# A change to a kernel

A Trainium2 kernel in Tile. Each change is traced through the code before it is run; then its result is given, and at the end why.

## The inputs

From the reference program:

~~~python
D_MODEL = 1024
BATCH = 1
SEQ = 256
DEPTH = 2
GRID_W = 64
CTX_LEN = 256
N_HEADS_A = 4
HEAD_DIM_A = 64
V_DIM_A = 2 * HEAD_DIM_A
ATTN_WIDTH = N_HEADS_A * V_DIM_A
SSM_WIDTH = D_MODEL // 2
SSM_GROUP = 16
SSM_GROUPS = SSM_WIDTH // SSM_GROUP
SSM_STATE = 64
D_FF = 4 * D_MODEL
Q_COLS = N_HEADS_A * 2 * HEAD_DIM_A
K_COLS = N_HEADS_A * 2 * HEAD_DIM_A
V_COLS = ATTN_WIDTH
U_COLS = SSM_WIDTH
G_COLS = 2 * D_MODEL
IN_SPLITS = (Q_COLS, Q_COLS + K_COLS, Q_COLS + K_COLS + V_COLS, Q_COLS + K_COLS + V_COLS + U_COLS)
IN_COLS = Q_COLS + K_COLS + V_COLS + U_COLS + G_COLS
Q_BLOCK = 128
ROPE_BASE = 10000.0
ROPE_AXIS_DIM = HEAD_DIM_A // 2
N_FREQ = ROPE_AXIS_DIM // 2
NORM_EPS = 1e-6
kernel_name = "hybrid_diffattn_s5_dit_trunk"
_drawn_inputs = setup_inputs
def setup_inputs(seed: int = 0) -> dict:
    key = jax.random.key(seed)
    ks = iter(jax.random.split(key, 40))
    def nrm(shape, std):
        return jax.random.normal(next(ks), shape, jnp.float32) * std
    D, G, P, Hg = D_MODEL, SSM_GROUPS, SSM_STATE, SSM_GROUP
    log_lo, log_hi = math.log(1e-3), math.log(1e-1)
    return {
        "x": nrm((BATCH, SEQ, D), 1.0),
        "c": nrm((BATCH, D), 1.0),
        "ctx": nrm((BATCH, CTX_LEN, D), 1.0),
        "c_ctx": nrm((D,), 1.0),
        "ada_w": nrm((DEPTH, D, 6 * D), 0.5 * D ** -0.5),
        "ada_b": nrm((DEPTH, 6 * D), 0.02),
        "norm_g": 1.0 + nrm((DEPTH, 4, D), 0.02),
        "w_in": nrm((DEPTH, D, IN_COLS), D ** -0.5),
        "gate_b": nrm((DEPTH, G_COLS), 0.02),
        "lam_qk": nrm((DEPTH, 4, HEAD_DIM_A), 0.1),
        "subln_g": 1.0 + nrm((DEPTH, V_DIM_A), 0.02),
        "w_br_a": nrm((DEPTH, ATTN_WIDTH, D), ATTN_WIDTH ** -0.5),
        "ssm_a_re": -0.5 * jnp.exp(nrm((DEPTH, 2, G, P), 0.05)),
        "ssm_a_im": jnp.pi * jnp.arange(P, dtype=jnp.float32) + nrm((DEPTH, 2, G, P), 0.01),
        "ssm_b_re": nrm((DEPTH, 2, G, P, Hg), (2 * Hg) ** -0.5),
        "ssm_b_im": nrm((DEPTH, 2, G, P, Hg), (2 * Hg) ** -0.5),
        "ssm_c_re": nrm((DEPTH, 2, G, Hg, P), (2 * P) ** -0.5),
        "ssm_c_im": nrm((DEPTH, 2, G, Hg, P), (2 * P) ** -0.5),
        "ssm_log_dt": log_lo + (log_hi - log_lo) * jax.random.uniform(next(ks), (DEPTH, 2, G), jnp.float32),
        "ssm_d": nrm((DEPTH, SSM_WIDTH), 0.5),
        "w_glu": nrm((DEPTH, SSM_WIDTH, SSM_WIDTH), SSM_WIDTH ** -0.5),
        "b_glu": nrm((DEPTH, SSM_WIDTH), 0.02),
        "w_br_s": nrm((DEPTH, SSM_WIDTH, D), SSM_WIDTH ** -0.5),
        "w_out": nrm((DEPTH, D, D), D ** -0.5),
        "w_mlp1": nrm((DEPTH, D, D_FF), D ** -0.5),
        "b_mlp1": nrm((DEPTH, D_FF), 0.02),
        "w_mlp2": nrm((DEPTH, D_FF, D), D_FF ** -0.5),
        "b_mlp2": nrm((DEPTH, D), 0.02),
    }
def setup_inputs(seed=0):
    import zlib
    import numpy as np
    out = dict(_drawn_inputs(seed))
    spreads = {}
    factors = {'norm_g': 3.332,
     'gate_b': 8.0,
     'lam_qk': 3.576,
     'subln_g': 6.556,
     'ssm_a_re': 200.0,
     'ssm_a_im': 23.504,
     'ssm_b_re': 131.056,
     'ssm_b_im': 123.104,
     'ssm_c_re': 131.616,
     'ssm_c_im': 126.752,
     'ssm_log_dt': 81.392,
     'w_glu': 3.566,
     'b_glu': 45.636,
     'b_mlp1': 6.52,
     'b_mlp2': 29.528}
    for name, (base, spread) in spreads.items():
        noise = np.random.default_rng([zlib.crc32(name.encode()), seed]).standard_normal(out[name].shape)
        drawn = base * np.exp(spread * noise) if base else spread * noise
        out[name] = jnp.asarray(drawn.astype(out[name].dtype))
    for name, factor in factors.items():
        out[name] = (out[name] * factor).astype(out[name].dtype)
    return out
~~~

## The kernel

This version passes the check below. Parts that the changes do not touch are left out, as marked.

~~~python
import math
from contextlib import ExitStack, nullcontext
import numpy as np
import concourse.bass as bass
import concourse.tile as tile
from concourse import mybir
F32 = mybir.dt.float32
F32R = mybir.dt.float32r
BF = mybir.dt.bfloat16
I32 = mybir.dt.int32
AF = mybir.ActivationFunctionType
OP = mybir.AluOpType
AX = mybir.AxisListType
D = 1024
DEPTH = 2
GRID_W = 64
NTOK = 256
NH = 4
NG = 32
HG = 16
NSTATE = 64
T = 8
NCH = NTOK // T
EPS = 1e-6
NUNIT = 114
U_U, U_K, U_V, U_Q, U_GA, U_GLU, U_GS, U_OUT, U_MLP = 0, 4, 8, 12, 16, 28, 30, 42, 50
V_GATE, V_B1, V_BGLU, V_D, V_SUB, NVEC = 0, 16, 48, 52, 56, 57
MAGIC = 12582912.0
HP = 0
TL = True
AJ = [13, 13]
SJ = [13, 13]
PM = [6, 0, 0, 0, 4]
AV = [(0, 0, 1, 2), (0, 0, 0, 1)]
KS = [3, 3]
LOT = 1
XNE = [1, 1]
VK = [(0, 0, 0, 0), (0, 0, 2, 2)]
VQ = [(2, 2, 2, 2), (2, 2, 2, 2)]
PK = [2, 2]
SN = [24, 32]
PAB = [3, 2]
LOP = [(0, U_U + i) for i in range(4)]
def trunk(tc, I, out):
    nc = tc.nc
    ctx = ExitStack()
    with ctx:
        P = lambda name, bufs, **k: ctx.enter_context(tc.tile_pool(name=name, bufs=bufs, **k))
        const = P("const", 1)
        act = P("act", 15)
        rawp = P("raw", 4)
        wp = P("w", 4)
        xp = P("xp", 3)
        mid = P("mid", 7)
        rowp = P("row", 1)
        small = P("small", 6)
        scn = P("scn", 2)
        perl = P("perl", 2)
        chk = P("chk", 1)
        dram = P("dram", 1, space=bass.MemoryType.DRAM)
        pa_ = P("pa", PAB[0], space=bass.MemoryType.PSUM)
        pd_ = P("pd", 1, space=bass.MemoryType.PSUM)
        pb_ = P("pb", PAB[1], space=bass.MemoryType.PSUM)
        pc_ = P("pc", 2, space=bass.MemoryType.PSUM)
        V, A, G, PE, S = nc.vector, nc.scalar, nc.gpsimd, nc.tensor, nc.sync
        def shaped(t, shape):
            n = 1
            for s in shape:
                n *= s
            v = t[:, :n]
            if len(shape) == 1:
                return v
            names = "abcde"[:len(shape)]
            return v.rearrange("p (" + " ".join(names) + ") -> p " + " ".join(names),
                               **{c: s for c, s in zip(names, shape)})
        def slot(shape, dt=F32, name="a"):
            return shaped(act.tile([128, 2048], dt, name=name, tag="a"), shape)
        def m2(n=512, dt=F32, name="m"):
            return mid.tile([128, 512], dt, name=name, tag="m")[:, :n]
        def xtile(name="x"):
            return xp.tile([128, 1024], F32, name=name, tag="x")
        def bank(name="mm"):
            return pa_.tile([128, 512], F32, name=name, tag="mm")
        def bbank(name="bb"):
            return pb_.tile([128, 512], F32, name=name, tag="bb")
        def tbank(name="tr"):
            return pc_.tile([128, 512], F32, name=name, tag="tr")
        def hp(n):
            return tc.high_priority(offset=n) if n else nullcontext()
        def f(ap):
            return ap.bitcast(F32)
        def split(hi, lo, src, eng=V):
            A.activation(hi, src, AF.Copy)
            eng.tensor_tensor(lo, src, f(hi), op=OP.subtract)
        def mm3(ps, sh, sl, mh, ml, first, last):
            PE.matmul(ps, sh, mh, start=first, stop=False)
            PE.matmul(ps, sh, ml, start=False, stop=False)
            PE.matmul(ps, sl, mh, start=False, stop=last)
        order = []
        for L in range(DEPTH):
            order += [(L, i) for i in range(U_U, U_V)] + [(L, i) for i in range(U_Q, U_GA)]
            order += [(L, i) for i in range(U_V, U_Q)]
# ... lines 103 to 115 left out
            order[mo:] = [(L, i) for i in seq]
        inact = {(L, U_OUT + i) for L in range(DEPTH) for i in (0, 1, 2, 3)}
        inact |= {(L, U_MLP + 8 * g + 4 + kp) for L in range(DEPTH) for g in (6, 7) for kp in range(2)}
        ready = {}
        pos = [0]
        def prefetch(n):
            while pos[0] < len(order) and len(ready) < n:
                L, i = order[pos[0]]
                pos[0] += 1
                with hp(HP):
                    raw = rawp.tile([128, 1024], F32, name="raw", tag="raw")
                    S.dma_start(out=raw, in_=I["wts"][L, i])
                    if (L, i) in inact:
                        both = slot([2, 1024], F32R, name="wact")
                        hi, lo = both[:, 0], both[:, 1]
                    else:
                        hi = wp.tile([128, 1024], F32R, name="whi", tag="whi")
                        lo = wp.tile([128, 1024], F32R, name="wlo", tag="wlo")
                    split(hi, lo, raw, G if (L, i) in LOP else V)
                ready[L, i] = (hi, lo)
        def unit(L, i, ahead=2):
            prefetch(1)
            assert (L, i) in ready, ((L, i), list(ready))
            u = ready.pop((L, i))
            prefetch(ahead)
            return u
        def uview(u, a):
            return [t.rearrange("p (a c) -> p a c", a=a) for t in u]
        cc = const.tile([128, 8, 2], F32, name="cc")
        S.dma_start(out=cc, in_=I["cc"])
        ident = const.tile([128, 128], F32, name="ident")
        rope = const.tile([128, 2, 256], F32, name="rope")
        vecs = [perl.tile([128, NVEC], F32, name="vec") for L in range(DEPTH)]
        junk = const.tile([128, 512], BF, name="junk")
        def sumsq(src, ss):
            A.activation(junk[:, :src.shape[-1]], src, AF.Square, accum_out=ss)
        def rsq(v, n):
            R = small.tile([128, 6, 4], F32, name="rsq")
# ... lines 154 to 167 left out
        def rms2(srcs):
            ss = small.tile([128, 4], F32, name="ss", tag="ss")
            sumsq(srcs[0], ss[:, 0:1])
            V.tensor_scalar(ss[:, 2:3], ss[:, 0:1], 1.0 / D, EPS, op0=OP.mult, op1=OP.add)
            sumsq(srcs[1], ss[:, 1:2])
            V.scalar_tensor_tensor(ss[:, 3:4], ss[:, 1:2], 1.0 / D, ss[:, 2:3], op0=OP.mult, op1=OP.add)
            return rsq(ss[:, 3:4], 1)
        cs = const.tile([128, 8, 32], F32, name="cs")
        V.memset(cs, 0.0)
        th = small.tile([128, 8, 2], F32, name="thc")
        A.activation(th, cc, AF.Tanh, scale=0.5)
        V.tensor_scalar(th, th, 0.5, 0.5, op0=OP.mult, op1=OP.add)
        V.tensor_tensor(cs[:, :, 0:2], cc, th, op=OP.mult)
        mods, ggd = {}, {}
        def rowld(L, g):
            ab = m2(name="ab")
            gr = m2(name="gr")
            S.dma_start(out=ab, in_=I["adab"][L, :, g])
            S.dma_start(out=gr, in_=I["grow"][L, :, g])
            return ab, gr
        def ada_gen(L, g):
            ps = pd_.tile([128, 512], F32, name="ada")
            ab = None
            if (L, g) == (0, 0):
                ab, gr = rowld(L, g)
            for k in range(8):
                if (L, g) == (0, 0) and k < 6:
                    full = slot([2, 1024], name="adaw")
                    S.dma_start(out=full.rearrange("p j c -> p (j c)"), in_=I["ada_w"][L, k * 128:(k + 1) * 128, 0:2048])
                for jp in range(2):
                    if (L, g) == (0, 0) and k < 6:
                        raw = full[:, jp]
                    else:
                        raw = rawp.tile([128, 1024], F32, name="raw", tag="raw")
                        S.dma_start(out=raw, in_=I["ada_w"][L, k * 128:(k + 1) * 128,
                                                           g * 2048 + jp * 1024:g * 2048 + (jp + 1) * 1024])
                    for jj in range(2):
                        j = 2 * jp + jj
                        PE.matmul(ps[32 * j:32 * j + 32, :], cs[:, k, :], raw[:, jj * 512:(jj + 1) * 512],
                                  start=(k == 0), stop=(k == 7))
                yield
            if ab is None:
                ab, gr = rowld(L, g)
            R = rowp.tile([128, 512], F32, name="row", tag="row")
            V.tensor_tensor(R, ps, ab, op=OP.add)
            lo, hi = slice(0, 64), slice(64, 128)
            if g == 0:
                V.scalar_tensor_tensor(R[hi], R[hi], 1.0, gr[hi], op0=OP.add, op1=OP.mult)
            elif g == 1:
                V.tensor_tensor(R[lo], R[lo], gr[lo], op=OP.mult)
            else:
                V.scalar_tensor_tensor(R[lo], R[lo], 1.0, gr[lo], op0=OP.add, op1=OP.mult)
                V.tensor_tensor(R[hi], R[hi], gr[hi], op=OP.mult)
            pt = ps
            for cb in range(4):
                PE.transpose(pt[:, cb * 128:(cb + 1) * 128], R[:, cb * 128:(cb + 1) * 128], ident)
            mt = perl.tile([128, 4, 4, 2], F32, name=f"mod{g}")
            V.tensor_copy(mt, pt.rearrange("p (cb j w) -> p j cb w", cb=4, j=4)[:, :, :, 0:2])
            mods[L, g] = mt.rearrange("p j cb v -> p (j cb) v")
            if g:
                dd = dram.tile([2, 1024], F32, name=f"ggd{L}_{g}")
                j0 = 0 if g == 1 else 2
                for j in range(2):
                    r = 32 * (j0 + j)
                    S.dma_start(out=dd[:, j * 512:(j + 1) * 512], in_=R[r:r + 2])
                ggd[L, g] = dd
            yield
        def gate_rep(L, which, vs):
            gg = slot([2, 1024], name="gg")
            d = ggd[L, 1 + which]
            nv = len(vs)
            S.dma_start(out=gg[:, 0:nv].rearrange("p v c -> p (v c)"),
                        in_=d[0:nv].rearrange("v c -> (v c)")[None, :].to_broadcast([128, nv * 1024]))
            return gg
        ssmt = {}
        def vt(n, eng, o, a, b, op):
            eng.tensor_tensor(o, a, b, op=op)
        def ssm_params(L):
# ... lines 246 to 251 left out
            def new():
                cnt[0] += 1
                return q[:, cnt[0] - 1]
            def ts(o, a, s1, s2, o0, o1):
                V.tensor_scalar(o, a, s1, s2, op0=o0, op1=o1)
            def stt(o, a, s, b, o0, o1):
                V.scalar_tensor_tensor(o, a, s, b, op0=o0, op1=o1)
            def tt(o, a, b, op):
                V.tensor_tensor(o, a, b, op=op)
            MU, AD, SU = OP.mult, OP.add, OP.subtract
# ... lines 262 to 264 left out
            def exp_(x, e, em1):
# ... lines 266 to 275 left out
                stt(e, t3, 1.0, s, AD, MU)
                if em1 is not None:
                    tt(t4, t3, s, MU)
                    ts(em1, s, -1.0, None, AD, OP.bypass)
# ... lines 280 to 286 left out
            exp_(a, ea, em1)
            yield
            c1 = 6.28125
            c2 = float(np.round((2 * math.pi - c1) * 2 ** 21) / 2 ** 21)
            c3 = 2 * math.pi - c1 - c2
            ts(t0, phi, 1.0 / (2 * math.pi), MAGIC, MU, AD)
# ... lines 293 to 308 left out
            stt(cm, sn, -2.0, sn, MU, MU)
            yield
            Lri = tb[:, 960:1536].rearrange("p (r k g) -> p r k g", r=2, k=9)
            Lr, Li = Lri[:, 0], Lri[:, 1]
# ... lines 313 to 332 left out
            for n in (1, 2, 4):
# ... lines 334 to 338 left out
                yr, yi = Lr[:, n + 1:2 * n + 1], Li[:, n + 1:2 * n + 1]
                tt(w, xr, br, MU)
                tt(w2, xi, bi, MU)
                tt(yr, w, w2, SU)
                tt(w, xr, bi, MU)
                tt(w2, xi, br, MU)
                tt(yi, w, w2, AD)
# ... lines 346 to 351 left out
            ar = perl.tile([128, 2, 2, 32], F32, name="ar")
# ... lines 353 to 359 left out
            ssmt[L]["et"] = [dram.tile([128, 8, 2, 128], F32, name=f"et{L}_{c}") for c in range(4)]
            ssmt[L]["cl"] = [dram.tile([128, 8, 2, 128], F32, name=f"cl{L}_{c}") for c in range(4)]
            ssmt[L]["kd"] = dram.tile([16, 32, 240], F32, name=f"kd{L}")
            yield
        def cmul(o, pr, pi, br, bi, n, engs, sign, shape):
            t = xtile("cm").rearrange("p (g s h) -> p g s h", g=shape[0], s=shape[1])
            e1, e2, e3 = engs
            e1.tensor_tensor(o, pr, br, op=OP.mult)
            e2.tensor_tensor(t, pi, bi, op=OP.mult)
            e3.tensor_tensor(o, o, t, op=sign)
        def ssm_chunk(L, c):
# ... lines 371 to 373 left out
            b2 = chk.tile([128, 2, 9, 16], F32, name="b2")
            b3 = chk.tile([128, 2, 8, 16], F32, name="b3")
            V.memset(b2[:, :, 8], 0.0)
            sh = [128, 8, 16]
            def bcast(a):
                return a[:, g8][:, :, None].to_broadcast(sh)
            t = m2(128, name="t").rearrange("p (g h) -> p g h", g=8)
            wr, wi, lr, li = (bcast(z[n]) for n in ("wr", "wi", "lr", "li"))
# ... lines 382 to 394 left out
            E = slot([2, 8, 128], name="E")
            pcg = z["pc"][:, :, :, g8]
            full = [128, 8, 8, 16]
            def pw(r, rev):
                a = pcg[:, r]
                if rev:
                    a = a[:, ::-1]
                return a.rearrange("p s g -> p g s")[:, :, :, None].to_broadcast(full)
            def hb(a):
                return a[:, :, None, :].to_broadcast(full)
            Ev = E.rearrange("p r g (s h) -> p r g s h", s=8)
            cmul(Ev[:, 0], pw(0, True), pw(1, True), hb(b3[:, 0]), hb(b3[:, 1]), 0, (V, V, V), OP.add, (8, 8))
            yield
            cmul(Ev[:, 1], pw(0, True), pw(1, True), hb(b3[:, 1]), hb(b3[:, 0]), 0, (G, G, V), OP.subtract, (8, 8))
            yield
            C = slot([8, 2, 128], name="CL")
            Cv = C.rearrange("p g r (s h) -> p g r s h", s=8)
            cmul(Cv[:, :, 0], pw(0, False), pw(1, False), hb(cch[:, 0]), hb(cch[:, 1]), 0, (V, V, V), OP.subtract, (8, 8))
            yield
            cmul(Cv[:, :, 1], pw(0, False), pw(1, False), hb(cch[:, 1]), hb(cch[:, 0]), 0, (G, G, V), OP.add, (8, 8))
            S.dma_start(out=z["cl"][c], in_=C)
            yield
            ET = slot([8, 2, 128], name="ET")
            for gp in range(4):
                pt = tbank("ett")
                for gi in range(2):
                    for r in range(2):
                        o = (gi * 2 + r) * 128
                        PE.transpose(pt[:, o:o + 128], E[:, r, 2 * gp + gi, :], ident)
                A.activation(ET[:, 2 * gp:2 * gp + 2].rearrange("p g r s -> p (g r s)"), pt, AF.Copy)
            S.dma_start(out=z["et"][c], in_=ET)
            yield
            pks = [tbank("kf"), tbank("kb")]
            b2f = b2.rearrange("p r g h -> p r (g h)")
            for d in range(2):
                ro = slice(64 * d, 64 * d + 64)
                for gi in range(8):
                    j, g2 = gi % 4, gi // 4
                    o = pks[d][32 * j:32 * j + 32, g2 * 128:(g2 + 1) * 128]
                    for r in range(2):
                        PE.matmul(o, b2f[ro, r, gi * 16:gi * 16 + 32], C[ro, gi, r, :],
                                  start=(r == 0), stop=(r == 1), tile_position=(64 * d, 32 * j))
            kt = m2(480, name="kt").rearrange("p (g n) -> p g n", g=2)
            pf, pb_ = (p[:, 0:256].rearrange("p (g n) -> p g n", g=2) for p in pks)
            V.tensor_copy(kt[:, :, 0:128], pb_)
            V.tensor_tensor(kt[:, :, 112:128], kt[:, :, 112:128], pf[:, :, 0:16], op=OP.add)
            V.tensor_copy(kt[:, :, 128:240], pf[:, :, 16:128])
            for j in range(4):
                S.dma_start(out=z["kd"][:, 8 * c + j:8 * c + j + 5:4], in_=kt[32 * j:32 * j + 16])
            z["done", c] = True
            yield
        def hstore(nt, name):
            per = 2048 // nt
            tl = [slot([per, nt], F32R, name=name) for _ in range(8 // per)]
            def get(k, n=1):
                t = tl[k // per]
                return t[:, k % per:k % per + n] if n > 1 else t[:, k % per]
            return get
        def norm_r(xt):
            return rms2([xt[:, 0:512], xt[:, 512:1024]])
        def norm_t(pt, xn, q):
            for j in range(4):
                PE.transpose(pt[:, j * 128:(j + 1) * 128], xn[:, (4 * q + j) * 128:(4 * q + j + 1) * 128], ident)
        def norm_e(pt, q, v, modA, modS, hh, hl, col, eng=V):
            hf = m2(name="hf")
            for j in range(4):
                k = 4 * q + j
                sl = slice(j * 128, (j + 1) * 128)
                if j % 2:
                    A.activation(hf[:, sl], pt[:, sl], AF.Identity, scale=modA[:, k, v:v + 1],
                                 bias=modS[:, k, v:v + 1])
                else:
                    V.tensor_scalar(hf[:, sl], pt[:, sl], modA[:, k, v:v + 1], modS[:, k, v:v + 1],
                                    op0=OP.mult, op1=OP.add)
            hf3 = hf.rearrange("p (j t) -> p j t", j=4)
            split(hh(4 * q, 4)[:, :, col:col + 128], hl(4 * q, 4)[:, :, col:col + 128], hf3, eng)
        def tail(n, load, mm, evac, gg, store, norm, ks):
            late = None
            for t in range(n):
# ... lines 474 to 476 left out
                ss = small.tile([128, 4], F32, name="ss", tag="ss")
                g2, v = gg(t)
                def first(half, ps):
                    src[half] = evac(t, half, ps)
                    sumsq(src[half], ss[:, half:half + 1])
                    if half == 0:
                        V.tensor_scalar(ss[:, 2:3], ss[:, 0:1], 1.0 / D, EPS, op0=OP.mult, op1=OP.add)
                    else:
                        V.scalar_tensor_tensor(ss[:, 3:4], ss[:, 1:2], 1.0 / D, ss[:, 2:3], op0=OP.mult, op1=OP.add)
                    rt[half] = m2(name="rt")
                    RTE[0 if evac is keep else 1][half].tensor_tensor(
                        rt[half], src[half], g2[:, v, half * 512:(half + 1) * 512], op=OP.mult)
                ps0 = (bank, bbank)[0]("mo")
# ... lines 490 to 492 left out
                mm(t, 1, ps1, range(ks))
                if late is not None:
                    late()
                mm(t, 1, ps1, range(ks, 8))
# ... lines 497 to 501 left out
                S.dma_start(out=store(t), in_=x)
                if norm is None:
                    continue
                modA, modS, hh, hl, col = norm(t)
                r = norm_r(x)
                xn = slot([1024], name="xn")
                for q in range(2):
                    if XNE[q]:
                        A.activation(xn[:, q * 512:q * 512 + 512], x[:, q * 512:q * 512 + 512], AF.Copy, scale=r)
                    else:
                        V.tensor_scalar(xn[:, q * 512:q * 512 + 512], x[:, q * 512:q * 512 + 512], r, None, op0=OP.mult)
                def late(xn=xn, v=v, t=t, modA=modA, modS=modS, hh=hh, hl=hl, col=col):
                    for q in range(2):
                        pt = tbank("ht")
                        for j in range(4):
                            PE.transpose(pt[:, j * 128:(j + 1) * 128], xn[:, (4 * q + j) * 128:(4 * q + j + 1) * 128],
                                         ident)
                        norm_e(pt, q, v, modA, modS, hh, hl, col, G if t < n - LOT else V)
            if late is not None:
                late()
        def keep(t, half, ps):
            return ps
        RTE = [[V, V], [G, G]]
        bgq = []
        def pump(n=1):
            for _ in range(n):
                while bgq:
                    try:
                        next(bgq[0])
                        break
                    except StopIteration:
                        bgq.pop(0)
                else:
                    return
        def run(g):
            for _ in g:
                pass
        def step(g, n):
            for _ in range(n):
                if next(g, "end") == "end":
                    return
        xs = [I["x"][t * 128:(t + 1) * 128] for t in range(4)]
        par = ssm_params(0)
        step(par, 1)
        ag = ada_gen(0, 0)
        step(ag, 2)
        S.dma_start(out=ident, in_=I["ident"])
        for c in range(4):
            bgq.append(ssm_chunk(0, c))
        xt, xr = [], []
        for t in range(4):
            if t % 2 == 0:
                xx = slot([2, 1024], name="x0")
            x = xx[:, t % 2]
            S.dma_start(out=x, in_=xs[t])
            xt.append(x)
            step(ag, 1)
        run(par)
        for t in range(4):
            r = norm_r(xt[t])
            A.activation(xt[t], xt[t], AF.Copy, scale=r)
        step(ag, 2)
        pump(PM[0])
        pre = []
        for t in range(2):
            for q in range(2):
                pt = (bank, bbank)[(2 * t + q) % 2]("ht")
                norm_t(pt, xt[t], q)
                pre.append(pt)
        run(ag)
        hh, hl = hstore(512, "hh"), hstore(512, "hl")
        prefetch(1)
        for t in range(4):
            for q in range(2):
                if t < 2:
                    pt = pre[2 * t + q]
                else:
                    pt = tbank("ht")
                    norm_t(pt, xt[t], q)
                norm_e(pt, q, 1 if t < 2 else 0, mods[0, 0][:, 8:16], mods[0, 0][:, 0:8], hh, hl, t * 128)
            prefetch(1 + t)
            pump(PM[1 + t])
        for L in range(DEPTH):
            S.dma_start(out=vecs[L], in_=I["vec"][L])
        S.dma_start(out=rope, in_=I["rope"])
        for L in range(DEPTH):
            last = L == DEPTH - 1
            li = 0.8 - 0.6 * math.exp(-0.3 * L)
            vec = vecs[L]
            z = ssmt[L]
            tiles = [2, 3] if last else [0, 1, 2, 3]
            ntl = len(tiles)
            nt = 256 if last else 512
            t0 = tiles[0]
            lc0 = 256 if last else 0
            if last:
                hh, hl = hh1, hl1
            hv = perl.tile([128, 21], F32, name="hv")
            V.tensor_scalar(hv[:, 0:16], vec[:, V_GATE:V_GATE + 16], 0.5, None, op0=OP.mult)
            V.tensor_scalar(hv[:, 16:20], vec[:, V_BGLU:V_BGLU + 4], 0.5, None, op0=OP.mult)
            V.tensor_scalar(hv[:, 20:21], vec[:, V_SUB:V_SUB + 1], 1.0 - li, None, op0=OP.mult)
            lq = m2(256, name="lamqk")
            S.dma_start(out=lq, in_=I["lamqk"][L:L + 1].to_broadcast([128, 256]))
            lq = lq.rearrange("p (a d) -> p a d", a=4)
            ls = small.tile([128, 4], F32, name="ls", tag="ss")
            lj = m2(128, name="lj").rearrange("p (a d) -> p a d", a=2)
            V.tensor_tensor(lj, lq[:, 0:4:2], lq[:, 1:4:2], op=OP.mult)
            V.tensor_reduce(ls[:, 0:2], lj, axis=AX.X, op=OP.add)
            A.activation(ls[:, 0:2], ls[:, 0:2], AF.Exp)
            V.tensor_tensor(ls[:, 2:3], ls[:, 1:2], ls[:, 0:1], op=OP.subtract)
            nlam = perl.tile([128, 1], F32, name="nlam")
            V.tensor_scalar(nlam, ls[:, 2:3], -li, None, op0=OP.add)
            def proj(u, mh, ml, c0, n, kn=8, b=0, name="pj", ps=None, bk=bank, o0=0):
                if ps is None:
                    ps = bk(name)
                wh, wl = uview(u, 8)
                for k in range(kn):
                    mm3(ps[:, o0:o0 + n], wh[:, b * kn + k], wl[:, b * kn + k], mh(k)[:, c0:c0 + n],
                        ml(k)[:, c0:c0 + n], k == 0, k == kn - 1)
                return ps
            def halves(units, mh, ml, name):
                us = [unit(L, i, 4 - len(units)) for i in units]
                pss = [(bbank if i >= PAB[0] else bank)(name) for i in range(len(units))]
                for c0 in (0, 256):
                    for u, ps in zip(us, pss):
                        proj(u, mh, ml, c0, 256, ps=ps, o0=c0)
                return pss
            if L == 0:
                bgq.append(ada_gen(0, 1))
                bgq.append(ada_gen(0, 2))
            uT = slot([4, 512], name="uT")
            ud = dram.tile([512, 512], F32, name=f"ud{L}")
            pss = halves([U_U + b for b in range(4)], hh, hl, "u")
            for b in range(4):
                A.activation(uT[:, b].rearrange("p (s e c) -> p e s c", s=8, e=2),
                             pss[b].rearrange("p (e s c) -> p e s c", e=2, s=8), AF.Copy)
                A.dma_start(out=ud[b * 128:(b + 1) * 128], in_=uT[:, b])
            U = slot([32, 64], name="U")
# ... lines 640 to 642 left out
            def rope_(dst, ps, n, scale):
                A.activation(dst, ps[:, :n], AF.Copy, scale=scale)
                lt = dst[:, n - 256:n]
                sh = m2(256, name="sh")
                V.stream_shuffle(sh, lt, [(i + 16) % 32 for i in range(32)])
                G.tensor_tensor(sh, sh, rope[:, 1], op=OP.mult)
                V.tensor_tensor(lt, lt, rope[:, 0], op=OP.mult)
                V.tensor_tensor(lt, lt, sh, op=OP.add)
            Vt = [slot([32, 2, 32], name="Vt") for _ in range(2)]
            Ur = U.rearrange("p g (e c) -> p g e c", e=2)[:, :, :, ::-1]
            def vgen():
                for c in range(4):
                    while ("done", c) not in z:
                        pump()
                    ET = slot([8, 2, 128], name="ETl")
                    S.dma_start(out=ET, in_=z["et"][c])
                    for g4 in range(2):
# ... lines 660 to 668 left out
                        for e in range(2):
                            A.activation(Vt[e][:, :, :, gs].rearrange("p i r g -> p g r i"),
                                         pv[:, :, :, 32 * e:32 * e + 32], AF.Copy)
                        yield
            vg = vgen()
            kT = slot([4, 512], name="kT")
            for b in range(4):
                ps = proj(unit(L, U_K + b), hh, hl, 0, 512, name="k")
                rope_(kT[:, b], ps, 512, 1.0)
                step(vg, VK[L][b])
                pump(PK[L])
            qT = slot([4, nt], name="qT")
            for b in range(4):
                ps = proj(unit(L, U_Q + b), hh, hl, lc0, nt, name="q")
                rope_(qT[:, b], ps, nt, 0.125)
                step(vg, VQ[L][b])
                pump()
            def scan():
                for i in range(1, 63):
                    cur, prev = Vt[i // 32][:, i % 32], Vt[(i - 1) // 32][:, (i - 1) % 32]
                    s1 = scn.tile([128, 2, 2, 32], F32, name="s1")
                    e = V if i <= SN[L] else G
                    e.tensor_tensor(s1, prev[:, None].to_broadcast([128, 2, 2, 32]), z["ar"], op=OP.mult)
                    e.tensor_tensor(cur, cur, s1[:, :, 0], op=OP.add)
                    e.tensor_tensor(cur, cur, s1[:, :, 1], op=OP.add)
                    yield
            def segtiles():
                if not last:
                    yield 0, 256
                    yield 1, 256
                yield 2, 512
                yield 3, 512
            oh, ol = slot([4, nt], F32R, name="oh"), slot([4, nt], F32R, name="ol")
            def att1(t, nk, h):
                qc = (t - t0) * 128
                mx = small.tile([128, 2], F32, name="mx", tag="mx")
                lsum = small.tile([128, 2], F32, name="lsum", tag="lsum")
# ... lines 706 to 719 left out
            def att2(t, nk, h, p, po):
                pt = tbank("pdt")
                nkt = nk // 128
                for j in range(nkt):
                    PE.transpose(pt[:, j * 128:(j + 1) * 128], p[:, j * 128:(j + 1) * 128], ident)
                pd = m2(nk, name="pdT")
                A.activation(pd, pt[:, :nk], AF.Copy)
                for j in range(nkt):
                    PE.matmul(po[:, h * 128:(h + 1) * 128], pd[:, j * 128:(j + 1) * 128],
                              Vk[:, j, h * 128:(h + 1) * 128], start=(j == 0), stop=(j == nkt - 1))
            def att3(t, po):
                qc = (t - t0) * 128
                ss = small.tile([128, 4], F32, name="sso", tag="ss")
# ... lines 733 to 781 left out
            def m1(k):
                return m1s[k // per][:, k % per]
            def ta(k):
                if k // per == len(tas):
                    tas.append(slot([per, nt], name="ta"))
                return tas[k // per][:, k % per]
            A_ = 2 if not last else 4
            ncol = 128 // A_
            S2 = []
            def s2copy():
# ... lines 792 to 794 left out
                for gh in range(2):
# ... lines 796 to 798 left out
                    F_, B_ = slice(0, 64), slice(64, 128)
# ... lines 800 to 823 left out
            def ygen():
                Ms = {}
                for gh in range(2):
                    M = slot([16, 128], name="M")
# ... lines 828 to 832 left out
                for b in range(8 // A_):
                    ps = bbank("y")
                    for a in range(A_):
                        for gi in range(4):
                            g = b * 4 * A_ + 4 * a + gi
                            if g % 4 == 0:
                                CL = xtile("CLl").rearrange("p (g r n) -> p g r n", g=4, r=2)
# ... lines 840 to 850 left out
            N = nt
# ... lines 852 to 877 left out
            def pa_unit(fp):
                u = unit(L, U_GA + 3 * fp)
                for b in range(2):
                    k = 2 * fp + b
                    pa = proj(u, lambda j: oh[:, j], lambda j: ol[:, j], 0, nt, kn=4, b=b, name="pa")
                    V.scalar_tensor_tensor(m1(k), m1(k), 1.0, pa[:, :nt], op0=OP.add, op1=OP.mult)
# ... lines 884 to 913 left out
            def yview(t, j):
                if last:
                    return t[:, j]
                return t[:, j].rearrange("p (s e c) -> p e s c", s=8, e=2)
# ... lines 918 to 937 left out
            xd = dram.tile([512, 1024], F32, name=f"xm{L}")
            def mo_mm(ti, half, ps, ks):
                c = slice(ti * 128, ti * 128 + 128)
                for k in ks:
                    wh, wl = ws[half, k // 2]
                    mm3(ps, mh(k)[:, c], ml(k)[:, c], wh[:, k % 2], wl[:, k % 2], k == 0, k == 7)
# ... lines 944 to 949 left out
            if not last:
                for g in range(3):
                    bgq.append(ada_gen(L + 1, g))
                bgq.append(ssm_params(L + 1))
                def later(c):
                    yield from ssm_chunk(L + 1, c)
                for c in range(4):
                    bgq.append(later(c))
            accs = [slot([2, 1024], name="acc") for _ in range(ntl // 2)]
            def acc(ti, half):
                return accs[ti // 2][:, ti % 2, half * 512:(half + 1) * 512]
            bias2 = xtile("bias2")
            S.dma_start(out=bias2, in_=I["b2"][L:L + 1].to_broadcast([128, 1024]))
            hid = {}
            def act2(fb, ps):
                if fb % 2 == 0:
                    hid[fb // 2] = slot([2, 2, nt], F32R, name="hid")
                zz = m2(nt, name="zz")
                V.tensor_scalar(zz, ps[:, :nt], vec[:, V_B1 + fb:V_B1 + fb + 1], 0.0, op0=OP.add, op1=OP.max)
                hi, lo = hid[fb // 2][:, fb % 2, 0], hid[fb // 2][:, fb % 2, 1]
                A.activation(hi, zz, AF.Square)
                G.tensor_tensor(zz, zz, zz, op=OP.mult)
                V.tensor_tensor(lo, zz, f(hi), op=OP.subtract)
                pump()
            def mlp1(fb):
                act2(fb, proj(unit(L, U_MLP + 8 * (fb // 4) + fb % 4), h2, l2, 0, nt, name="m1p", bk=bbank))
            NGRP = 8
# ... lines 977 to 982 left out
            for grp in range(NGRP - 1):
# ... lines 984 to 986 left out
                def hk(k, hl_, c):
                    return hid[(4 * grp + k) // 2][:, k % 2, hl_, c]
                if not end:
                    for half in range(2):
                        ws = [uview(unit(L, U_MLP + 8 * grp + 4 + 2 * half + kp), 2) for kp in range(2)]
                        for ti in range(ntl):
# ... lines 993 to 1000 left out
                            if ti % 2:
                                pump()
                    for fb in range(2, 4):
                        mlp1(4 * grp + 4 + fb)
                else:
                    for g in bgq:
                        run(g)
                    bgq.clear()
                    gg = gate_rep(L, 1, [0] if last else [0, 1])
                    ws = [[uview(unit(L, U_MLP + 8 * g + 4 + 2 * half + kp, 0 if (half, g, kp) == (1, 7, 1) else 1), 2)
                           for g in (6, 7) for kp in range(2)] for half in range(2)]
                    if not last:
                        hh1, hl1 = hstore(512, "hh"), hstore(512, "hl")
                        xd = dram.tile([512, 1024], F32, name=f"xe{L}")
                    def m2_mm(ti, half, ps, ks):
                        c = slice(ti * 128, ti * 128 + 128)
                        for k in ks:
                            wh, wl = ws[half][k // 2]
                            mm3(ps, hk(k, 0, c), hk(k, 1, c), wh[:, k % 2], wl[:, k % 2], k == 0, k == 7)
                    def add(ti, half, ps):
                        V.tensor_tensor(acc(ti, half), ps, acc(ti, half), op=OP.add)
                        return acc(ti, half)
# ... lines 1023 to 1026 left out
                    tail(ntl, lambda ti: old[ti], m2_mm, add, lambda ti: (gg, vv(ti)),
                         (lambda ti: out[ti * 128:(ti + 1) * 128]) if last else (lambda ti: xs[tiles[ti]]),
                         None if last else
                         (lambda ti: (mods[L + 1, 0][:, 8:16], mods[L + 1, 0][:, 0:8], hh1, hl1, tiles[ti] * 128)), KS[1])
def _blocks_a(w, cols):
    k = w.shape[0] // 128
    return w[:, cols].reshape(k, 128, -1, 128).transpose(2, 1, 0, 3)
def _blocks_b(w, n):
    k = w.shape[0] // 128
    return w.reshape(k // 2, 2, 128, n, 512).transpose(3, 0, 2, 1, 4)
def layout(x, c, ctx, c_ctx, ada_w, ada_b, norm_g, w_in, gate_b, lam_qk, subln_g, w_br_a,
           ssm_a_re, ssm_a_im, ssm_b_re, ssm_b_im, ssm_c_re, ssm_c_im, ssm_log_dt, ssm_d,
           w_glu, b_glu, w_br_s, w_out, w_mlp1, b_mlp1, w_mlp2, b_mlp2):
    r = {}
    perm = lambda a: a.reshape(NCH, T, D).transpose(1, 0, 2).reshape(NTOK, D)
    r["x"] = np.concatenate([perm(ctx[0]), perm(x[0])], 0)
    r["cc"] = np.stack([c[0], c_ctx], -1).reshape(8, 128, 2).transpose(1, 0, 2)
    r["ada_w"] = ada_w
    ab = ada_b.reshape(DEPTH, 3, 4, 512).transpose(0, 2, 1, 3)
    r["adab"] = np.repeat(ab, 32, axis=1)
    g = norm_g.reshape(DEPTH, 4, 2, 512)
    gr = np.stack([np.concatenate([g[:, 0], g[:, 0]], 1), np.concatenate([g[:, 1], g[:, 1]], 1),
                   np.concatenate([g[:, 2], g[:, 3]], 1)], 2)
    r["grow"] = np.repeat(gr, 32, axis=1)
    un = []
    for L in range(DEPTH):
        A = lambda w, lo, hi: _blocks_a(w, slice(lo, hi)).reshape(-1, 128, 1024)
        def A4(w):
            b = _blocks_a(w, slice(0, w.shape[1]))
            return b.reshape(-1, 2, 128, 512).transpose(0, 2, 1, 3).reshape(-1, 128, 1024)
        wi = w_in[L]
        parts = [A(wi, 1536, 2048), A(wi, 512, 1024), _blocks_b(wi[:, 1024:1536], 1).reshape(-1, 128, 1024),
                 A(wi, 0, 512)]
        ga, gs = A(wi, 2048, 3072), A(wi, 3072, 4096)
        bra, brs = A4(w_br_a[L]), A4(w_br_s[L])
        for fp in range(4):
            parts += [bra[fp:fp + 1], ga[2 * fp:2 * fp + 2]]
        parts.append(A4(w_glu[L]))
        for fp in range(4):
            parts += [brs[fp:fp + 1], gs[2 * fp:2 * fp + 2]]
        parts.append(_blocks_b(w_out[L], 2).reshape(-1, 128, 1024))
        m1 = A(w_mlp1[L], 0, 4096)
        m2 = _blocks_b(w_mlp2[L], 2).reshape(2, 8, 2, 128, 1024)
        for gp in range(8):
            parts += [m1[4 * gp:4 * gp + 4], m2[:, gp].reshape(4, 128, 1024)]
        un.append(np.concatenate(parts, 0))
    r["wts"] = np.stack(un)
    assert r["wts"].shape[1] == NUNIT
    fm = lambda a: a.reshape(DEPTH, -1, 128).transpose(0, 2, 1)
    r["vec"] = np.concatenate([fm(gate_b), fm(b_mlp1), fm(b_glu), fm(ssm_d), fm(subln_g)], 2)
    r["b2"] = b_mlp2
    r["lamqk"] = lam_qk.reshape(DEPTH, 256)
    dp = lambda a: a.transpose(0, 1, 3, 2).reshape(DEPTH, 128, NG)
    ld = np.repeat(ssm_log_dt[:, :, None, :], NSTATE, axis=2).reshape(DEPTH, 128, NG)
    r["sa"] = np.stack([dp(ssm_a_re), dp(ssm_a_im), ld], 2)
    bb = lambda a: a.transpose(0, 1, 3, 2, 4).reshape(DEPTH, 128, NG, HG)
    cb = lambda a: a.transpose(0, 1, 4, 2, 3).reshape(DEPTH, 128, NG, HG)
    r["sbc"] = np.stack([bb(ssm_b_re), bb(ssm_b_im), cb(ssm_c_re), cb(ssm_c_im)], 2)
    nf = 16
    inv = (np.float32(10000.0) ** (-np.arange(nf, dtype=np.float32) / np.float32(nf))).astype(np.float32)
    tok = np.arange(NTOK).reshape(NCH, T).T.reshape(-1)
    ang = np.stack([(tok // GRID_W).astype(np.float32)[:, None] * inv,
                    (tok % GRID_W).astype(np.float32)[:, None] * inv], 0)
    cos, sin = np.cos(ang).transpose(0, 2, 1), np.sin(ang).transpose(0, 2, 1)
    co = np.concatenate([cos, cos], 1).reshape(64, NTOK)
    si = np.concatenate([-sin, sin], 1).reshape(64, NTOK)
    r["rope"] = np.stack([np.concatenate([co, co]), np.concatenate([si, si])], 1)
    r["ident"] = np.eye(128, dtype=np.float32)
    return {k: np.ascontiguousarray(v, dtype=np.float32) for k, v in r.items()}
def build(arrays):
    import concourse.bacc as bacc
    nc = bacc.Bacc("TRN2", target_bir_lowering=False, num_devices=1)
    I = {k: nc.dram_tensor("in_" + k, v.shape, mybir.dt.from_np(v.dtype), kind="ExternalInput").ap()
         for k, v in arrays.items()}
    out = nc.dram_tensor("out_0", (NTOK, D), F32, kind="ExternalOutput").ap()
    with tile.TileContext(nc, schedule_with_timeline_sim=TL) as tc:
        trunk(tc, I, out)
    return nc
def kernel(**inputs):
    from concourse.bass_utils import run_bass_kernel_spmd
    arrays = layout(**{k: np.asarray(v) for k, v in inputs.items()})
    nc = build(arrays)
    r = run_bass_kernel_spmd(nc, [{"in_" + k: v for k, v in arrays.items()}], core_ids=[0])
    o = r.results[0]["out_0"]
    return np.ascontiguousarray(o.reshape(T, NCH, D).transpose(1, 0, 2).reshape(1, NTOK, D))
~~~

## The check

Each version is built for the chip and then run in the instruction-level simulator with its race detector on. The run must end, and the outputs must be finite and agree with the reference within bounds. A version can fail by a data race, a semaphore race, a deadlock, NaN or inf, wrong values, a read of memory that it has not written, or a refusal by the build. The simulator fills memory that was never written with NaN and refuses most reads of bytes that still belong to an earlier tile. Tile gives a tile its slot at its first write; tiles of one tag take their slots in the order in which the code first writes them, while other ready work may be reordered; a deadlock over slots is found when the kernel is built.

## Change 1, to the kernel above

~~~diff
--- before.py
+++ after.py
@@ -24,13 +24,14 @@
 EPS = 1e-6
 NUNIT = 114
 U_U, U_K, U_V, U_Q, U_GA, U_GLU, U_GS, U_OUT, U_MLP = 0, 4, 8, 12, 16, 28, 30, 42, 50
-V_GATE, V_B1, V_BGLU, V_D, V_SUB, NVEC = 0, 16, 48, 52, 56, 57
+V_GATE, V_B1, V_BGLU, V_D, V_SUB, V_AB, V_G0, NVEC = 0, 16, 48, 52, 56, 57, 73, 81
 MAGIC = 12582912.0
 HP = 0
 TL = True
 AJ = [13, 13]
 SJ = [13, 13]
 PM = [6, 0, 0, 0, 4]
+AK = 5
 AV = [(0, 0, 1, 2), (0, 0, 0, 1)]
 KS = [3, 3]
 LOT = 1
@@ -53,7 +54,7 @@
         xp = P("xp", 3)
         mid = P("mid", 7)
         rowp = P("row", 1)
-        small = P("small", 6)
+        small = P("small", 5)
         scn = P("scn", 2)
         perl = P("perl", 2)
         chk = P("chk", 1)
@@ -182,20 +183,17 @@
         def rowld(L, g):
             ab = m2(name="ab")
             gr = m2(name="gr")
-            S.dma_start(out=ab, in_=I["adab"][L, :, g])
-            S.dma_start(out=gr, in_=I["grow"][L, :, g])
+            S.dma_start(out=ab, in_=I["adab"][L, :, g - 1])
+            S.dma_start(out=gr, in_=I["grow"][L, :, g - 1])
             return ab, gr
         def ada_gen(L, g):
             ps = pd_.tile([128, 512], F32, name="ada")
-            ab = None
-            if (L, g) == (0, 0):
-                ab, gr = rowld(L, g)
             for k in range(8):
-                if (L, g) == (0, 0) and k < 6:
+                if (L, g) == (0, 0) and k < AK:
                     full = slot([2, 1024], name="adaw")
                     S.dma_start(out=full.rearrange("p j c -> p (j c)"), in_=I["ada_w"][L, k * 128:(k + 1) * 128, 0:2048])
                 for jp in range(2):
-                    if (L, g) == (0, 0) and k < 6:
+                    if (L, g) == (0, 0) and k < AK:
                         raw = full[:, jp]
                     else:
                         raw = rawp.tile([128, 1024], F32, name="raw", tag="raw")
@@ -206,13 +204,16 @@
                         PE.matmul(ps[32 * j:32 * j + 32, :], cs[:, k, :], raw[:, jj * 512:(jj + 1) * 512],
                                   start=(k == 0), stop=(k == 7))
                 yield
-            if ab is None:
-                ab, gr = rowld(L, g)
             R = rowp.tile([128, 512], F32, name="row", tag="row")
-            V.tensor_tensor(R, ps, ab, op=OP.add)
             lo, hi = slice(0, 64), slice(64, 128)
             if g == 0:
-                V.scalar_tensor_tensor(R[hi], R[hi], 1.0, gr[hi], op0=OP.add, op1=OP.mult)
+                A.activation(R[:, 0:256], ps[:, 0:256], AF.Copy)
+                V.tensor_copy(R[:, 256:512], ps[:, 256:512])
+            else:
+                ab, gr = rowld(L, g)
+                V.tensor_tensor(R, ps, ab, op=OP.add)
+            if g == 0:
+                pass
             elif g == 1:
                 V.tensor_tensor(R[lo], R[lo], gr[lo], op=OP.mult)
             else:
@@ -222,7 +223,15 @@
             for cb in range(4):
                 PE.transpose(pt[:, cb * 128:(cb + 1) * 128], R[:, cb * 128:(cb + 1) * 128], ident)
             mt = perl.tile([128, 4, 4, 2], F32, name=f"mod{g}")
-            V.tensor_copy(mt, pt.rearrange("p (cb j w) -> p j cb w", cb=4, j=4)[:, :, :, 0:2])
+            ptv = pt.rearrange("p (cb j w) -> p j cb w", cb=4, j=4)[:, :, :, 0:2]
+            if g:
+                V.tensor_copy(mt, ptv)
+            else:
+                def col(o, n):
+                    return vecs[L][:, o:o + 4 * n].rearrange("p (j c) -> p j c", j=n)[:, :, :, None].to_broadcast(
+                        [128, n, 4, 2])
+                V.tensor_tensor(mt, ptv, col(V_AB, 4), op=OP.add)
+                V.scalar_tensor_tensor(mt[:, 2:4], mt[:, 2:4], 1.0, col(V_G0, 2), op0=OP.add, op1=OP.mult)
             mods[L, g] = mt.rearrange("p j cb v -> p (j cb) v")
             if g:
                 dd = dram.tile([2, 1024], F32, name=f"ggd{L}_{g}")
@@ -434,6 +443,8 @@
                     for r in range(2):
                         PE.matmul(o, b2f[ro, r, gi * 16:gi * 16 + 32], C[ro, gi, r, :],
                                   start=(r == 0), stop=(r == 1), tile_position=(64 * d, 32 * j))
+            if (L, c) == (0, 0):
+                yield
             kt = m2(480, name="kt").rearrange("p (g n) -> p g n", g=2)
             pf, pb_ = (p[:, 0:256].rearrange("p (g n) -> p g n", g=2) for p in pks)
             V.tensor_copy(kt[:, :, 0:128], pb_)
@@ -543,24 +554,32 @@
         xs = [I["x"][t * 128:(t + 1) * 128] for t in range(4)]
         par = ssm_params(0)
         step(par, 1)
+        for L in range(DEPTH):
+            S.dma_start(out=vecs[L], in_=I["vec"][L])
         ag = ada_gen(0, 0)
         step(ag, 2)
         S.dma_start(out=ident, in_=I["ident"])
         for c in range(4):
             bgq.append(ssm_chunk(0, c))
-        xt, xr = [], []
-        for t in range(4):
+        xt = []
+        def xload():
+            t = len(xt)
             if t % 2 == 0:
-                xx = slot([2, 1024], name="x0")
-            x = xx[:, t % 2]
+                xx.append(slot([2, 1024], name="x0"))
+            x = xx[-1][:, t % 2]
             S.dma_start(out=x, in_=xs[t])
             xt.append(x)
-            step(ag, 1)
-        run(par)
-        for t in range(4):
+        def xnorm(t):
             r = norm_r(xt[t])
             A.activation(xt[t], xt[t], AF.Copy, scale=r)
-        step(ag, 2)
+        xx = []
+        for t in range(2):
+            xload()
+            step(ag, 1)
+        step(ag, 4)
+        run(par)
+        for t in range(2):
+            xnorm(t)
         pump(PM[0])
         pre = []
         for t in range(2):
@@ -571,18 +590,20 @@
         run(ag)
         hh, hl = hstore(512, "hh"), hstore(512, "hl")
         prefetch(1)
-        for t in range(4):
+        xload()
+        xload()
+        prefetch(4)
+        for q in range(2):
+            for t in range(2):
+                norm_e(pre[2 * t + q], q, 1, mods[0, 0][:, 8:16], mods[0, 0][:, 0:8], hh, hl, t * 128)
+        for t in (2, 3):
+            xnorm(t)
+        for t in (2, 3):
             for q in range(2):
-                if t < 2:
-                    pt = pre[2 * t + q]
-                else:
-                    pt = tbank("ht")
-                    norm_t(pt, xt[t], q)
-                norm_e(pt, q, 1 if t < 2 else 0, mods[0, 0][:, 8:16], mods[0, 0][:, 0:8], hh, hl, t * 128)
-            prefetch(1 + t)
+                pt = tbank("ht")
+                norm_t(pt, xt[t], q)
+                norm_e(pt, q, 0, mods[0, 0][:, 8:16], mods[0, 0][:, 0:8], hh, hl, t * 128)
             pump(PM[1 + t])
-        for L in range(DEPTH):
-            S.dma_start(out=vecs[L], in_=I["vec"][L])
         S.dma_start(out=rope, in_=I["rope"])
         for L in range(DEPTH):
             last = L == DEPTH - 1
@@ -1043,9 +1064,9 @@
     r["cc"] = np.stack([c[0], c_ctx], -1).reshape(8, 128, 2).transpose(1, 0, 2)
     r["ada_w"] = ada_w
     ab = ada_b.reshape(DEPTH, 3, 4, 512).transpose(0, 2, 1, 3)
-    r["adab"] = np.repeat(ab, 32, axis=1)
+    r["adab"] = np.repeat(ab, 32, axis=1)[:, :, 1:]
     g = norm_g.reshape(DEPTH, 4, 2, 512)
-    gr = np.stack([np.concatenate([g[:, 0], g[:, 0]], 1), np.concatenate([g[:, 1], g[:, 1]], 1),
+    gr = np.stack([np.concatenate([g[:, 1], g[:, 1]], 1),
                    np.concatenate([g[:, 2], g[:, 3]], 1)], 2)
     r["grow"] = np.repeat(gr, 32, axis=1)
     un = []
@@ -1073,7 +1094,8 @@
     r["wts"] = np.stack(un)
     assert r["wts"].shape[1] == NUNIT
     fm = lambda a: a.reshape(DEPTH, -1, 128).transpose(0, 2, 1)
-    r["vec"] = np.concatenate([fm(gate_b), fm(b_mlp1), fm(b_glu), fm(ssm_d), fm(subln_g)], 2)
+    r["vec"] = np.concatenate([fm(gate_b), fm(b_mlp1), fm(b_glu), fm(ssm_d), fm(subln_g),
+                               fm(ada_b[:, 0:2048]), fm(norm_g[:, 0])], 2)
     r["b2"] = b_mlp2
     r["lamqk"] = lam_qk.reshape(DEPTH, 256)
     dp = lambda a: a.transpose(0, 1, 3, 2).reshape(DEPTH, 128, NG)
~~~

### Trace

1. Hunks in order.
 - Constants: `V_AB`=57 (16 columns), `V_G0`=73 (8 columns), `NVEC`=81, `AK = 5`.
 - `small` goes from 6 to 5 bufs (tags rsq, ss, th, mx, lsum).
 - `rowld` indexes DRAM with `g - 1`.
 - `ada_gen`: five `adaw` slots in tag "a" instead of six, so k=5..7 take tag "raw". For g=0, R is a plain copy of `ps` by two engines, and bias and gain are applied from `vecs[L]` after the transposes.
 - `ssm_chunk`: a new `yield` for (0, 0) between the K matmuls into `pks` (tag "tr", 2 banks) and their evacuation into `kt` (tag "m").
 - Prologue: `vecs` DMA moved up; x tiles 0,1 loaded and normed first, 2,3 after `run(ag)`; `prefetch(4)` moved up; `PM[1]` and `PM[2]` no longer used.
 - `layout`: adab and grow lose g=0; vec gains two groups.

2. Vector columns. 57+16=73 and 73+8=81, matching `NVEC`. The old widths are 16+32+4+4+1=57. `fm(ada_b[:, 0:2048])` gives block b = columns 128b..128b+127. `mt` is p, j, cb, v, and ada column j·512+cb·128+p is block 4j+cb. `col(V_AB, 4)` reads 57+4j+c, so it agrees. `col(V_G0, 2)` has 8 columns against `mt[:, 2:4]`, blocks 0..7 of norm_g[:, 0]. The result is (scale+bias+1)·g, the old value.

3. Are the new operands legal? `ptv` is the one PSUM input of the `tensor_tensor`; `col` lies in SBUF with a zero step. `scalar_tensor_tensor` has two SBUF inputs, both starting at partition 0, with the output over its own input element for element. `vecs[L]` is written by `S.dma_start(out=vecs[L], ...)` ahead of `run(ag)`, for both layers, so L=1 is covered too.

4. R by two engines. ScalarE reads `ps[:, 0:256]` and VectorE `ps[:, 256:512]`: one bank, all quadrants. The Trainium skill says in PSUM that two engines on one bank and quadrant collide even when both read. Tile tracks accesses to one tensor by bank and serializes these two, and they write disjoint halves of R. The transposes into `ps` follow both reads by dependency. No collision remains.

5. `rowld`. g=1 reads index 0 and g=2 index 1. The grow stack is now [norm 1 twice; norms 2 and 3], the old entries 1 and 2. adab `[:, :, 1:]` matches. For g=0 `rowld` is never called.

6. Space. vec grows 24·4·2 = 192 bytes. One fewer buffer of rsq (96), thc (64), ss (16), mx (8) and lsum (8) saves 192. Growth is nil. With five ss and rsq buffers, each `xnorm` consumes its R at once, so five suffice in the printed uses; att1 is partly left out.

7. `ag` trips. `step(ag, 2)` runs k=0,1; the x loop k=2,3; `step(ag, 4)` k=4..7. `run(ag)` resumes at R. k=5,6,7 use six raw tiles over four slots; each is released by its matmuls, which need only `cs` and the DMA. Then the weight raws follow. Whi and wlo have 4 slots and `prefetch(4)` leaves four ready units. That closes.

8. Tag "a" order: adaw0, adaw1, x0, adaw2..4, then E, C, ET, second x0, hh and hl. Only 6+3+1+4=14 of these, before what ssm_params may take, against 15; adaw and E, C, ET also release early. The pre tiles use two "mm" banks (of 3) and two "bb" banks (of 2), read by `norm_e` before any further use. Nothing is stuck here.

9. The new yield. How far does `pump(PM[0])` with 6 go? Printed yields of chunk 0 are: after Ev0 (1), Ev1 (2), Cv0 (3), Cv1 (4), ET (5), then the new one (6), then the end (7). Lines 371-373 and 382-394 of `ssm_chunk` are left out; a yield there would shift this by one. On the printed lines, the sixth `next` runs `pks = [tbank("kf"), tbank("kb")]` and all matmuls, and stops before `V.tensor_copy(kt[:, :, 0:128], pb_)`. Before the change, the same six ran through the evacuation.

10. What comes between that stop and the next resume? Pre transposes (mm, bb), `run(ag)` (pd), `norm_e` on pre, `xnorm`, then the loop for t=2: `pt = tbank("ht")`. Tag "tr" has `pc_` with 2 bufs; kf and kb own both. They are free only after the reads by `V.tensor_copy(kt[:, :, 0:128], pb_)`, the add from `pf` and the copy to `kt[:, :, 128:240]`. These are traced later: `pump(PM[1 + t])` at t=2 is `PM[3]` = 0, and at t=3 `PM[4]` = 4, after all four ht tiles.

11. Could the scheduler simply lift the kt copies ahead of the ht transposes? They are ready once the matmuls end, except for kt's slot. kt is `m2(480)`, tag "m". Before it in code order stand the hf tiles of t=2 and t=3. hf of t=2, q=0 is first written by `V.tensor_scalar(hf[:, sl], pt[:, sl], ...)`, which reads ht. First writes within a tag keep code order, so kt must wait for that hf however many of the seven slots are free.

12. The circle: ht(t=2,q=0) waits for a "tr" slot from kf or kb; that release waits for reads which write kt; kt waits behind hf(t=2,q=0) in tag "m"; hf waits for ht. No other reader can free kf or kb. It is a slot cycle that the build would find.

13. If one hidden yield exists, pump 6 stops after ET with "tr" free, and `pump(4)` at t=3 runs matmuls and evacuation without an ht between. Then the cycle is absent. The new yield would in that case amount only to one fewer pump, a weak purpose; on the printed lines it splits the evacuation off exactly at the sixth pump.

14. Remaining: `xx = []` is set before `xload` runs; `norm_e` with v=1 for t<2 and v=0 after is unchanged; hh and hl columns t·128 cover 0..511. Nothing else found.

15. Weighing. Values, layout and the bank sharing hold. The one fault is the held pair of "tr" banks across the t=2 and t=3 transposes, certain on every schedule if the printed yields are all there are. The forecast is a deadlock over slots at build, with the hidden lines of `ssm_chunk` as the reservation.

Verdict before the run: it deadlocks (chance of passing: 35 in 100).

### Result

The version deadlocked.

~~~text
DeadlockException: Deadlock detected!
Tile b2_1018 (needed by I-1020, InstMemset from kernel.py::385) is waiting for a slot of tag 'b2' (without tag= or offset=, a tile's tag is its name) of pool 'chk' (bufs=1); all of that tag's slots are held by b2_596.
Tile ht_540 (needed by I-541, InstMatmult from kernel.py::468) is waiting for a slot of tag 'tr' of pool 'pc' (bufs=2); all of that tag's slots are held by kb_388, kf_387.
Tile whi_861 (needed by I-863, InstActivation from kernel.py::94) is waiting for a slot of tag 'whi' (without tag= or offset=, a tile's tag is its name) of pool 'w' (bufs=4); all of that tag's slots are held by whi_457, whi_466, whi_472, whi_478.
Tile raw_1039 (needed by I-1040, InstDMACopy from kernel.py::128) is waiting for a slot of tag 'raw' (without tag= or offset=, a tile's tag is its name) of pool 'raw' (bufs=4); all of that tag's slots are held by raw_859, raw_865, raw_871, raw_939.
If the tiles on a line above must be live at the same time, raise bufs= for their tag or give some of them another tag.
  line 1130, in kernel: nc = build(arrays)
  line 1124, in build: with tile.TileContext(nc, schedule_with_timeline_sim=TL) as tc:
~~~

## Trying a fix

Step 12's circle is confirmed: `ht_540` is refused a "tr" slot by `kb_388` and `kf_387`, with `pc` at bufs=2. The other lines likely follow from it. Resuming chunk 0 once before the t=2 transposes keeps the new yield and writes `kt` ahead of that `hf`.

~~~diff
--- before.py
+++ after.py
@@ -599,4 +599,5 @@
         for t in (2, 3):
             xnorm(t)
+        pump(1)
         for t in (2, 3):
             for q in range(2):
~~~

The seventh resume traces all three evacuations before any late `ht`, and `kt` then follows only the four early `hf` tiles in tag "m". `pump(4)` afterwards enters chunk 1 at the same point as in the passing kernel, so b2 is in the old order. The remaining risks are five buffers in `small` under the partly hidden attention, the raised prefetch and hidden slots of tag "a"; each looks mild. Chance of passing: 86 in 100.

The patched version passed the check.

The run confirms that resuming once before the late transposes removes the deadlock; it was not run on a chip. The patch cures the fault. It gives up only deferring chunk 0's evacuation past those transposes. "follows only the four early `hf` tiles in tag "m"" is false: `t = m2(128, name="t")` in `ssm_chunk` precedes `kt` there too. The try's link to the other message lines remains a guess.

## Why change 1 failed

The rule that decides is that tiles of one tag are first written in code order, as the stated check says. Traced evacuations could otherwise move ahead once the matmuls end. Before the change the sixth resume traced matmuls and evacuation together, so on the printed yields no `yield` left both `tr` banks held across the late `ht` tiles. That `kt` behind `hf` stopped the move stays likely, since the message names neither.

On a chip. The build stops while the instructions are being ordered, so no program exists and nothing reaches a chip.

The trace in hindsight. Steps 9 to 12 decided it. The counts recheck: six `next` calls, 14 tiles of tag "a", six raw tiles over four slots, and 192 bytes on each side before any padding.

One small slip: step 1 lists a `small` tag "th", whose name in the code is "thc"; step 6 describes that tile's bytes rightly under "thc".

Steps 9 and 13 rested on left-out lines of `ssm_chunk`. The first result settles that doubt, since both banks are held when the late `ht` asks. The `hf` link of step 11 is named by no message and stays likely. The patched version's pass showed no second fault.

To carry over. When a `yield` is added between a generator's PSUM writes and their evacuation, count the resumes and look at what is first written in code before the generator resumes. The circle closes when a tile of the same PSUM tag there finds no slot but those the generator holds, and a tile that depends on it comes ahead of the evacuation's target in that target's tag. A spare PSUM slot, or a target that waits for no such tile, leaves the circle open.
